# A change to a kernel

A Trainium2 kernel in raw Bass. Each change is traced through the code before it is run; then its result is given, and at the end why.

## The inputs

From the reference program:

~~~python
D_MODEL = 1024
BATCH = 1
SEQ = 1024
DEPTH = 1
DEC_BATCH = 8
DEC_SEQ = 4
PAST_LEN = 256
PAGE_SIZE = 128
HEAD_DIM = 64
W_FOX = D_MODEL // 4
W_NSA = D_MODEL // 4
W_HG = D_MODEL // 2
H_FOX = W_FOX // HEAD_DIM
H_NSA = W_NSA // HEAD_DIM
DK_HG = 128
DV_HG = 128
H_HG = W_HG // DV_HG
N_NSA_BRANCH_KV = 6
P_IN = 3 * W_FOX + H_FOX + W_NSA + N_NSA_BRANCH_KV * HEAD_DIM + 3 * H_NSA + 2 * H_HG * DK_HG + 2 * W_HG
Q_BLOCK = 128
FOX_FGATE_BIAS = 4.0
CMP_LEN = 32
CMP_STRIDE = 16
CMP_HIDDEN = 128
SLC_LEN = 64
SLC_TOPN = 16
N_LOCAL_FORCED = 2
WINDOW = 512
N_BUCKETS = 32
MAX_DIST = 128
HG_CHUNK = 64
N_EXPERTS = 16
N_GROUPS = 4
E_PER_GROUP = N_EXPERTS // N_GROUPS
TOPK = 2
D_EXPERT = 256
ALPHA = (2 * DEPTH) ** 0.25
BETA = (8 * DEPTH) ** -0.25
EPS = 1e-5
NEG = -1e30
BIG = 1e30
TINY = 1e-30
F32 = jnp.float32
kernel_name = 'hybrid_fox_nsa_hgrn2_grouped_moe_step'
~~~

The reference program's inputs, by name, type and shape:

~~~text
x_prompt: float32 [1, 1024, 1024]
x_sample: float32 [8, 4, 1024]
cache_fox_kv: float32 [1, 20, 128, 2, 4, 64]
cache_fox_logf: float32 [1, 20, 128, 4]
cache_nsa_kv: float32 [1, 20, 128, 4, 64]
state_nsa_win: float32 [1, 8, 256, 2, 64]
state_hgrn: float32 [1, 8, 4, 128, 128]
page_table: int32 [8, 2]
ln_in_g: float32 [1024]
ln_in_b: float32 [1024]
w_in: float32 [1, 1024, 3472]
b_in: float32 [1, 3472]
hg_lb_logits: float32 [1, 512]
hg_norm_g: float32 [1, 128]
nsa_cmp_w1: float32 [1, 2, 32, 64, 128]
nsa_cmp_w2: float32 [1, 2, 128, 64]
nsa_cmp_pe: float32 [1, 2, 32, 64]
rel_bias_table: float32 [32, 4]
w_out: float32 [1, 1024, 1024]
ln1_g: float32 [1, 1024]
ln1_b: float32 [1, 1024]
router_w: float32 [1024, 16]
router_bias: float32 [16]
exp_w1: float32 [1, 16, 1024, 256]
exp_w3: float32 [1, 16, 1024, 256]
exp_w2: float32 [1, 16, 256, 1024]
ln2_g: float32 [1, 1024]
ln2_b: float32 [1, 1024]
~~~

## The kernel

This version passes the check below. Parts that the changes do not touch are left out, as marked.

~~~python
import math
from contextlib import ExitStack
import numpy as np
import concourse.bass as bass
from concourse import mybir
F32 = mybir.dt.float32
I32 = mybir.dt.int32
ALU = mybir.AluOpType
ACT = mybir.ActivationFunctionType
AXX = mybir.AxisListType.X
P = 128
D = 1024
NC = D // P
# ... lines 14 to 22 left out
NE, FE = 16, 256
HR = 64
HALVES = NE + (2 * NTOK - NE) // HR
SEG = HALVES // 4
TILES = HALVES // 2
SLOTS = HALVES * HR
NLIM = -(-NTOK // HR)
assert HALVES == 4 * SEG
# ... lines 31 to 56 left out
def shape_constants():
    parts, at = [], 0
# ... lines 59 to 66 left out
    put("ident", np.eye(P))
# ... lines 68 to 95 left out
    put("limits", np.tile(np.where(np.arange(NLIM) > 0, np.arange(NLIM) * float(HR), -1.0), (P, 1)))
# ... lines 97 to 104 left out
    for n, m_ in enumerate(LEVELS):
# ... lines 106 to 121 left out
        self.sems, self.count, self.at = {}, {}, {}
# ... lines 123 to 133 left out
class Engine:
# ... lines 135 to 138 left out
    def at(self, event):
        key, n = self.ev.known[event] if self.ev.known else ("counting", 1)
        return self.ev.sem(key), n
# ... lines 142 to 144 left out
        self.last = self.key
# ... lines 146 to 148 left out
    def free(self, ring):
        n, depth = self.jobs.get(ring, -1) + 1, len(self.banks[ring])
        return self.at(("drained", ring, n - depth) if n >= depth else "ident_in")
    def emptied(self, ring):
        return self.at(("drained", ring, self.jobs[ring]))
    def bank(self, ring):
        n = self.jobs[ring] = self.jobs.get(ring, -1) + 1
        return self.banks[ring][n % len(self.banks[ring])]
# ... lines 157 to 168 left out
def program(nc, ctx, I, O_, known):
    ev = Events(nc, ctx, known)
    arena = ctx.enter_context(nc.sbuf_tensor("arena", [P, 53200], F32))
    banks = {r: [ctx.enter_context(nc.psum_tensor(f"{r}{n}", [P, 512], F32))[:, :] for n in range(4)] for r in ("vec", "act")}
    banks["turned"], banks["summed"] = banks["act"][0:3], banks["act"][3:4]
# ... lines 174 to 194 left out
    C = {n: consts[:, a:a + w] for n, (a, w) in CONST.items()}
    ident, ones = C["ident"], C["ones"]
# ... lines 197 to 211 left out
    tail = 53200 - 2 * 4096 - NC * NTOK
    z = Zone(tail)
    xT = z.take(NC * NTOK, NC)
    W = [z.take(4096, NC) for _ in range(2)]
    W_nkvg = Zone(z.at - 8192).take(NC * 400, NC)
# ... lines 217 to 229 left out
    lncol = zs.take(2 * NC, 2)
# ... lines 231 to 247 left out
    S = [[z.take(1024) for _ in range(2)] for _ in range(2)]
# ... lines 249 to 256 left out
    Wo = [Zone(attention_end + n * 4096).take(4096, NC) for n in (1, 0)]
    QN0 = Zone(attention_end).take(4 * SEQ, 4)
    assert attention_end + 4096 <= top
    zr = Zone(attention_end + NC * D)
    KC, VC, KCs, VCs, LFc = zr.take(64), zr.take(64), zr.take(120), zr.take(DB * 64, DB), zr.take(DB * NP * H, DB, NP)
    z = Zone(body + 4 * NTOK)
    X = z.take(NT * D, NT)
# ... lines 264 to 274 left out
    x1T = z.take(NC * NTOK, NC)
    Wgu = Zone(z.at - 4096).take(4 * NC * 512, 4, NC)
    z.take(3 * NC * 512)
    Wd = Zone(body - 4 * NTOK).take(4 * 2 * D, 4, 2)
    rbias, rw = zr.take(NE), zr.take(NC * 32, NC)
# ... lines 280 to 294 left out
    in_row, in_tile = zi.take(2 * NT * HR, 2 * NT), zi.take(2 * NT * HALVES, 2 * NT)
    zi.take(8 * TILES)
    rcmp = zi.take(HALVES * NE, HALVES)
    hid, hT = [zx.take(FE) for _ in range(2)], [zx.take(2 * P, 2) for _ in range(2)]
    eb = [zx.take(FE) for _ in range(2)]
    xg = [X[:, n, :].rearrange("p (c n) -> p c n", c=NC) for n in range(4)]
# ... lines 301 to 311 left out
    assert zx.at <= attention_end + NC * D
    zy = Zone(body + 4 * NTOK + NT * D)
    xgT = [zy.take(D, NC) for _ in range(2)]
# ... lines 315 to 323 left out
        return p[:n], p[n:n + 1], p[n + 1:]
    w_view = I["w_in"][0].rearrange("(c p) n -> p c n", p=P)
    PAIRS = [(h, i, kinds) for h in range(H) for i in range(8) for kinds in (("fox", "slc"), ("win", "cmp"))]
    def unit_keys(kind, i):
        if kind == "cmp":
            return 0, min(8 * i + 7, NCMP), 1
        first = max(0, i - 4) if kind == "win" else 0
        return first * P, (i + 1 - first) * P, i + 1 - first
    def local_blocks(i):
        blocks = range(max(0, i - 4), i + 1)
        return [[b for b in blocks if b % 2 == odd] for odd in range(2)]
    def score_chunks(i, kinds):
        if kinds[0] == "win":
            even, odd = (len(b) * P for b in local_blocks(i))
            return [(0, a, n) for a, n in ((0, even), (even, odd)) if n] + [(1, 0, unit_keys("cmp", i)[1])] * (len(kinds) - 1)
        return [(j, a, min(512, unit_keys(kind, i)[1] - a)) for a in (0, 512) for j, kind in enumerate(kinds) if a < unit_keys(kind, i)[1]]
    def bias_pieces(h, i, kind, a, n):
        first, L, _ = unit_keys(kind, i)
        if kind == "fox":
            off = min(n, i * P - a)
            whole = [(0, off, cumf[h % 2][:, a:a + off])] if off > 0 else []
            return whole + ([(n - P, P, foxdiag[h % 2][:, i, :])] if a + n == L else [])
        if kind == "cmp":
            return [(0, n, skew(strip_s[h % 2], 896 - P * i + 31, [16, n]))]
        if kind == "win":
            blocks = local_blocks(i)[a > 0]
            return [(0, n, skew(strip_w[h % 2], WIN - P * i + blocks[0] * P, [2 * P, len(blocks)], [1, P]))]
        return [(0, n, strip_s[h % 2][:, 896 - P * i + a:896 - P * i + a + n])]
    def least(i, kind, j):
        return 3 + 4 * j + sum(len(bias_pieces(0, i, kind, a, n)) for k, a, n in score_chunks(i, (kind,)))
    def score_tiles(d):
# ... lines 355 to 361 stand in the diff
            ("x0_loaded", "x1_loaded", "gu0_a_loaded", "gu1_a_loaded", "gu2_a_loaded", "gu3_a_loaded", "gu0_b_loaded", "gu1_b_loaded", "gu2_b_loaded", "gu3_b_loaded", "gu_half", "d0_loaded", "d1_loaded", "d2_loaded", "d3_loaded", "xt_filled", "xt_by_act", "xt_by_vec", "gu_filled", "exp_done",
             "silu_steps", "hidden_done", "ht_filled", "ht_done", "dn_filled", "y_left", "y_right", "y0_stored", "y1_stored")}
    x1_rows = nc.dram_tensor("x1_rows", (NTOK, D), F32, kind="Internal").ap()
    y_rows = nc.dram_tensor("y_rows", (SLOTS, D), F32, kind="Internal").ap()
    block = ctx.enter_context(nc.Block())
    def bcast(src, n):
        return bass.AP(src.tensor, src.offset, [[0, P], [1, n]])
    def after(k, n):
        return not isinstance(k, int) or k >= n
    def at_position(stream, j):
        return bass.ds(j + stream * SEG, 1)
    def load_gate_up(e, stream, expert, part, **only):
        slot, one, rows_of = (stream + 1) % 4, bass.ds(expert, 1), slice(part * D // 2, (part + 1) * D // 2)
        chunks = slice(part * NC // 2, (part + 1) * NC // 2)
        for dst, src in ((Wgu[:, slot, chunks, 0:FE], I["exp_w1"]), (Wgu[:, slot, chunks, FE:], I["exp_w3"])):
            e.dma_start(dst, src[0, one, rows_of].rearrange("e (c p) f -> p (e c) f", p=P), **only).then_inc(msem[f"gu{stream}_{'ab'[part]}_loaded"], 16)
    def load_down(e, stream, expert, **only):
        slot, one = (stream + 1) % 4, bass.ds(expert, 1)
        e.dma_start(Wd[:, slot], I["exp_w2"][0, one].rearrange("e (c p) f -> p (e c) f", p=P), **only).then_inc(msem[f"d{stream}_loaded"], 16)
    @block.sync
    def _(e):
        E = Engine(ev, e, "sync")
        xp, xs = I["x_prompt"][0], I["x_sample"].rearrange("b t d -> (b t) d")
        e.dma_start(onehot[0:33, :], I["bucket_rows"]).then_inc(*E.moved("bucket_in"))
        for t in range(NT):
            e.dma_start(X1[:rows(t), t, :], xp[t * P:(t + 1) * P] if t < 8 else xs).then_inc(*E.moved(f"x{t}_in"))
            if t == 2:
                e.dma_start(ident, I["consts"][:, 0:P]).then_inc(*E.moved("ident_in"))
                for n, name in enumerate(("ln_in_g", "ln_in_b")):
                    e.dma_start(lncol[:, n, :], I[name].rearrange("(c p) -> p c", p=P), allow_slow_non_contiguous=True).then_inc(*E.moved("lncol_in"))
        b = I["b_in"][0]
# ... lines 393 to 457 left out
        e.wait_ge(*E.at("VC ready"))
# ... lines 459 to 466 left out
        def load_wo(half, chunks):
            cols, name = slice(half * 512, half * 512 + 512), f"wo{half}_in"
            if chunks.start < 4:
                e.dma_start(Wo[half][0:64, chunks, :], wo_rows[0][:, chunks, cols]).then_inc(*E.moved(name))
                e.dma_start(Wo[half][64:128, chunks, :], wo_rows[1][:, chunks, cols]).then_inc(*E.moved(name))
            else:
                e.dma_start(Wo[half][:, chunks, :], wo_rows[2][:, chunks.start - 4:chunks.stop - 4, cols]).then_inc(*E.moved(name))
        load_wo(0, slice(0, 4))
        load_wo(0, slice(4, 8))
# ... lines 476 to 479 left out
        for h in range(2, H):
# ... lines 481 to 484 left out
            load_wo(1, slice(2 * h - 4, 2 * h - 2))
        for h in range(2, H):
            e.wait_ge(*E.at(("queries read", h)))
            load_wo(1, slice(2 * h, 2 * h + 2))
# ... lines 489 to 521 left out
        def next_gate_up(j, p):
            first, second = ((stream, expert_at(stream, j), fresh_at(stream, j)) for stream in (p, 2 + p))
            for part, read in enumerate(("gu_half", "gu_filled")):
# ... lines 525 to 535 left out
        with e.Fori(2, SEG) as j:
# ... lines 537 to 540 left out
        next_down(SEG - 1, 1)
# ... lines 542 to 547 left out
    def _(e):
        E = Engine(ev, e, "tensor")
        E.banks = banks
# ... lines 551 to 558 left out
        e.wait_ge(*E.at("ident_in"))
        def turn_normal(g):
            for t in GROUPS[g]:
                e.wait_ge(*E.at(("x normal", t)))
            for c in range(NC):
# ... lines 564 to 566 left out
                for n, t in enumerate(GROUPS[g]):
                    r = rows(t)
                    last = e.transpose(bk[:, n * P:n * P + r], X1[:r, t, c * P:(c + 1) * P], ident[:r, :r])
                last.then_inc(*E.filled(ring, ("x transposed pe", g)))
        def project(k, m, third):
# ... lines 572 to 575 left out
            for c in range(NC):
                last = mm(bk[:, 0:n], W[k % 2][:, c, m * P:(m + 1) * P], xT[:, c, a:a + n], start=c == 0, stop=c == NC - 1)
            last.then_inc(*E.filled("act", ("w_in used", k)))
        def project_values(h):
            for tiles in (range(0, 4), range(4, 8), range(8, 9)):
                e.wait_ge(*E.free("vec"))
                bk = E.bank("vec")
                for t in tiles:
                    r, o = rows(t), t % 4 * P
                    for c in range(NC):
                        last = mm(bk[:r, o:o + P], xT[:, c, t * P:t * P + r], W[h % 2][:, c, 3 * P:4 * P], start=c == 0, stop=c == NC - 1)
                last.then_inc(*E.filled("vec", ("w_in used", h)))
        def sample_tile(w, width, k):
# ... lines 589 to 591 left out
            for c in range(NC):
                for g in range(4):
                    last = mm(bk[NS * g:NS * g + NS, 0:n], xT[:, c, SEQ:], w[:, c, g * n:(g + 1) * n], start=c == 0, stop=c == NC - 1)
            last.then_inc(*E.filled("vec", ("w_in used", k)))
        def token_tile(t, w, width, k):
# ... lines 597 to 601 left out
            for c in range(NC):
                last = mm(bk[:r, 0:width], xT[:, c, t * P:t * P + r], w[:, c, 0:width], start=c == 0, stop=c == NC - 1)
# ... lines 604 to 606 left out
        for n, piece in enumerate(pieces_of(0)):
            if n < 3:
                e.wait_ge(*E.at(("xT ready", n)))
# ... lines 610 to 616 left out
        for h in range(H):
# ... lines 618 to 621 left out
            for l in range(8):
                for x in [("level q", h, l), ("level k", h, l)] if l < 7 else [("k", h), ("projected", h, 0)]:
                    e.wait_ge(*E.at(x))
                for g in range(2):
                    e.wait_ge(*E.free("vec"))
                    bk = E.bank("vec")
                    for c in range(4):
                        ch = slice((4 * g + c) * P, (4 * g + c + 1) * P)
# ... lines 630 to 639 left out
            for g in range(2):
                e.wait_ge(*E.free("act"))
                bk = E.bank("act")
                for c in range(4):
                    last = e.transpose(bk[:, c * P:(c + 1) * P], ke[:, (4 * g + c) * P:(4 * g + c + 1) * P], ident)
# ... lines 645 to 647 left out
            e.transpose(bk[:NS, 0:P], ke[:, SEQ:], ident).then_inc(*E.filled("act"))
            e.wait_ge(*E.at(("KeT", h)))
            e.wait_ge(*E.at(("V ready", h)))
# ... lines 651 to 689 left out
        def turn_keys(t):
# ... lines 691 to 693 left out
            for h in range(H):
                last = e.transpose(bk[0:64, h * P:(h + 1) * P], fkv[:, t, h * HD:(h + 1) * HD], ident)
            last.then_inc(*E.filled("act"))
        def turn_sparse_keys(t):
# ... lines 698 to 700 left out
            for n, a in enumerate((0, 64, 256 if t % 2 else 192)):
                last = e.transpose(bk[:, n * P:(n + 1) * P], nkvg[:, t, a:a + P], ident)
            last.then_inc(*E.filled("vec"))
        def turn_cached_keys(b):
            e.wait_ge(*E.free("act"))
            bk = E.bank("act")
            for n in range(4):
                last = e.transpose(bk[:, n * P:(n + 1) * P], KVT[:, b + n // NP, n % NP, :], ident)
# ... lines 709 to 716 left out
        for t in range(NT):
            token_tile(t, W_nkvg, 400, 6)
            if t == 0:
# ... lines 720 to 722 left out
                e.transpose(bk[:, 0:32], pe_sb[0:32, :], ident[0:32, 0:32]).then_inc(*E.filled("vec"))
# ... lines 724 to 740 left out
        def compressed_keys():
            e.wait_ge(*E.at(("cmp hidden", 0)))
# ... lines 743 to 745 left out
        def compressed_values():
            e.wait_ge(*E.at(("cmp hidden", 1)))
# ... lines 748 to 764 left out
        def scores(d):
            h, i, kinds = PAIRS[d]
            for j, a, n in score_chunks(i, kinds):
# ... lines 768 to 770 left out
                s = slice(0, 64) if kind == "fox" or odd else slice(64, 128)
# ... lines 772 to 780 left out
        def transposes(d):
            h, i, kinds = PAIRS[d]
            e.wait_ge(*E.at(("probs", d)))
            for j, kind in enumerate(kinds):
                _, L, nb = unit_keys(kind, i)
                for a in range(0, nb, 4):
                    e.wait_ge(*E.free("turned"))
                    bk = E.bank("turned")
                    for c in range(min(4, nb - a)):
                        n = min(P, L)
                        last = e.transpose(bk[:n, c * P:(c + 1) * P], score_tiles(d)[j][:, (a + c) * P:(a + c) * P + n], ident)
                    last.then_inc(*E.filled("turned", ("probs turned", d)))
        def values(d):
# ... lines 794 to 804 left out
            else:
                bk = E.banks["summed"][0]
# ... lines 807 to 819 left out
        e.wait_ge(*E.at("LF ready"))
        decay_rows(0)
        E.stage("attn")
        e.wait_ge(*E.at("QT ready"))
        e.wait_ge(*E.at("queries copied"))
# ... lines 825 to 827 left out
        for d in range(n + 3):
            if d == 1:
# ... lines 830 to 833 left out
                e.wait_ge(*E.at("KC ready"))
            if d == 2:
                e.wait_ge(*E.emptied("act"))
            if d == 4:
                e.wait_ge(*E.at("VC ready"))
# ... lines 839 to 852 left out
        def project_out(t, half, between=None):
            r = rows(t)
            if t == 0:
                e.wait_ge(*E.at(f"wo{half}_in"))
            e.wait_ge(*E.free("vec"))
            bk = E.bank("vec")
            for c in range(NC):
                src = oTh[:, c - 4, t * P:t * P + r] if c >= 4 else QT[:, c, t * P:t * P + r]
                last = mm(bk[:r], src, Wo[half][:, c, :], start=c == 0, stop=c == NC - 1)
# ... lines 862 to 864 left out
        def project_samples():
# ... lines 866 to 868 left out
            for c in range(NC):
                src = oTh[:, c - 4, SEQ:NTOK] if c >= 4 else oTs[:, c, :]
                for g in range(4):
                    last = mm(bk[32 * g:32 * g + 32, 0:256], src, Wo[g // 2][:, c, g % 2 * 256:g % 2 * 256 + 256], start=c == 0, stop=c == NC - 1)
            last.then_inc(*E.filled("vec"))
        def turn_sample_keys():
            e.wait_ge(*E.free("vec"))
            bk = E.bank("vec")
            for j, src in enumerate((fkv8[:NS, 0:P], fkv8[:NS, P:2 * P], nkvg8[:NS, 64:192], nkvg8[:NS, 256:384])):
                last = e.transpose(bk[:, j * NS:(j + 1) * NS], src, ident[:NS, :NS])
            last.then_inc(*E.filled("vec"))
            e.wait_ge(*E.at("sparse_keys_in"))
            for b in range(0, DB, 2):
                e.wait_ge(*E.free("act"))
                bk = E.bank("act")
                for n in range(4):
                    last = e.transpose(bk[:, n * P:(n + 1) * P], KK[:, b + n // NP, n % NP, :], ident)
                last.then_inc(*E.filled("act"))
        def turn_fox_keys():
            e.wait_ge(*E.at("fox_cache_in"))
            for b in range(DB):
                e.wait_ge(*E.free("act"))
                bk = E.bank("act")
                for c in range(2):
                    for j in range(NP):
                        last = e.transpose(bk[:, (2 * c + j) * P:(2 * c + j + 1) * P], FoxK[:, b, j, c * P:(c + 1) * P], ident)
# ... lines 895 to 912 left out
        def sample_scores():
            e.wait_ge(*E.at("sample keys"))
            e.wait_ge(*E.at("sparse keys turned"))
            e.wait_ge(*E.at("fox keys turned"))
            group = lambda b: slice(32 * (b // 2), 32 * (b // 2) + 32)
# ... lines 918 to 927 left out
            for s, slot in ((slice(64, 128), 2), (slice(0, 64), 3)):
# ... lines 929 to 940 left out
        def turn_sample_probs():
            for k in range(4):
# ... lines 943 to 945 left out
                if k < 3:
                    e.transpose(bk[:, 0:P], Ss[k][:, 0:P], ident)
                    e.transpose(bk[:, P:2 * P], Ss[k][:, P:2 * P], ident)
                    last = e.transpose(bk[:NS, 2 * P:3 * P], Ss[k][:, 2 * P:SK], ident)
                else:
                    last = e.transpose(bk[:NCMPS, 0:P], Ss[k][:, 0:NCMPS], ident)
                last.then_inc(*E.filled("act"))
        def sample_values():
# ... lines 954 to 967 left out
            for bb in range(2):
                for j in (2, 0, 1):
                    n = NS if j == 2 else P
                    for k, new, old in ((1, slice(192, 256), slice(64, 128)), (2, slice(320, 384), slice(0, 64))):
# ... lines 972 to 979 left out
        def turn_sample_sums():
# ... lines 981 to 983 left out
            for n in range(4):
                last = e.transpose(bk[:, n * P:(n + 1) * P], fox_sums[:, n * P:(n + 1) * P], ident)
# ... lines 986 to 988 left out
            e.transpose(bk[:, 0:P], sparse_sums, ident).then_inc(*E.filled("vec"))
        def turn_x1(t):
            e.wait_ge(*E.at(("x1", t)))
            r = rows(t)
            for half in range(2):
                ring = "act" if half else "vec"
                e.wait_ge(*E.free(ring))
                bk = E.bank(ring)
                for c in range(4):
                    last = e.transpose(bk[:, c * P:c * P + r], X[:r, t, (4 * half + c) * P:(4 * half + c + 1) * P], ident[:r, :r])
                last.then_inc(*E.filled(ring, ("x1 read", t)))
        def route_logits(g):
# ... lines 1001 to 1008 left out
            for c in range(NC):
                o = slice(32 * (c % 4), 32 * (c % 4) + 32)
                last = mm(bk[o, 0:n], rw[:, c, :], x1T[:, c, a:a + n], start=c < 4, stop=c >= 4)
            last.then_inc(*E.filled("act"))
        def late_logits(tiles, bk):
            for t in tiles:
# ... lines 1015 to 1017 left out
                for c in range(NC):
                    o = slice(32 * (c % 4), 32 * (c % 4) + 32)
                    last = mm(bk[o, a:a + n], rw[:, c, :], x1T[:, c, t * P:t * P + n], start=c < 4, stop=c >= 4)
            return last
        def sum_logits(g):
# ... lines 1023 to 1025 left out
            for n, t in enumerate(ROUTED[g]):
# ... lines 1027 to 1051 left out
            if t == 6:
                sum_logits(1)
        project_samples()
        project_out(7, 0)
        turn_x1(6)
        project_out(7, 1)
        turn_x1(8)
        ahead = E.jobs["act"] + 2
        e.wait_ge(*E.at(("drained", "act", ahead - len(banks["act"]))))
        late_logits((6, 8), banks["act"][ahead % len(banks["act"])])
        turn_x1(7)
        e.wait_ge(*E.free("act"))
        late_logits((7,), E.bank("act")).then_inc(*E.filled("act"))
        sum_logits(2)
        e.wait_ge(*E.at("choices"))
        e.wait_ge(*E.free("vec"))
        bk = E.bank("vec")
        n = NT * NE
        mm(bk[:, 0:n], C["before"], rm.rearrange("p t n -> p (t n)"), start=True, stop=False)
        mm(bk[:, 0:n], ones, csum[:, 0:NT, :].rearrange("p t n -> p (t n)"), start=False, stop=True)
        mm(bk[:, n:n + NE], ones, csum[:, NT, :], start=True, stop=True).then_inc(*E.filled("vec"))
        e.wait_ge(*E.free("vec"))
        bk = E.bank("vec")
        for x in range(2 * NT):
            e.wait_ge(*E.at(("rows placed", x // NT)))
            last = mm(bk[0:HR, 0:HALVES], in_row[:, x, :], in_tile[:, x, :], start=x == 0, stop=x == 2 * NT - 1)
        last.then_inc(*E.filled("vec"))
        e.wait_ge(*E.emptied("act"))
        e.wait_ge(*E.at("turns counted"))
        n = TILES * 8
        mm(order_bank[:, 0:n], C["before"], in_turn.rearrange("p k t -> p (k t)"), start=True, stop=False)
# ... lines 1083 to 1101 stand in the diff
            if after(k, 1):
                e.wait_ge(msem["hidden_done"], k)
            for part, read in enumerate(("gu_half", "gu_filled")):
                for g in range(2):
                    e.wait_ge(msem[f"gu{2 * g + p}_{'ab'[part]}_loaded"], 32 * j + 32)
                for c in range(part * NC // 2, (part + 1) * NC // 2):
                    for g in range(2):
                        o, slot = slice(HR * g, HR * g + HR), (2 * g + p + 1) % 4
                        last = mm(gu_bank[p][o], xgT[p][:, c, o], Wgu[:, slot, c, :], start=c == 0, stop=c == NC - 1)
                last.then_inc(msem[read], 1)
        def down(k, j, p):
            e.wait_ge(msem["ht_done"], k + 2)
            for g in range(2):
                e.wait_ge(msem[f"d{2 * g + p}_loaded"], 16 * j + 16)
            for half, done in enumerate(("y_left", "y_right")):
                e.wait_ge(msem[done], k + 1)
                for f in range(2):
                    for g in range(2):
                        o, slot = slice(HR * g, HR * g + HR), (2 * g + p + 1) % 4
                        last = mm(dn_bank[half][o], hT[p][:, f, o], Wd[:, slot, f, half * 512:(half + 1) * 512], start=f == 0, stop=f == 1)
                last.then_inc(msem["dn_filled"], 1)
        turn_rows(0, 0, 0)
        turn_rows(1, 1, 1)
        gate_up(0, 0, 0)
        e.wait_ge(*E.at("places known"))
        for t in range(8):
            last = mm(order_bank[:, 256:296], in_place[:, t, :], ordered[:, t].rearrange("p v n -> p (v n)"), start=t == 0, stop=t == 7)
        last.then_inc(*E.done("order known"))
        def two_tiles(i, odd):
            turn_rows(2 * i + 2, 0, 0 if odd else 2)
            turn_hidden(2 * i, 0)
            gate_up(2 * i + 1, i, 1)
            down(2 * i, i, 0)
            turn_rows(2 * i + 3, 1, 1 if odd else 3)
            turn_hidden(2 * i + 1, 1)
            gate_up(2 * i + 2, i + 1, 0)
            down(2 * i + 1, i, 1)
        two_tiles(0, False)
        with e.Fori(0, SEG // 2 - 1) as i:
            two_tiles(2 * i + 1, True)
            two_tiles(2 * i + 2, False)
        turn_hidden(TILES - 2, 0)
        gate_up(TILES - 1, SEG - 1, 1)
        down(TILES - 2, SEG - 1, 0)
        turn_hidden(TILES - 1, 1)
        down(TILES - 1, SEG - 1, 1)
    @block.scalar
    def _(e):
        E = Engine(ev, e, "scalar")
        E.banks = banks
        act = e.activation
        def roots(g):
            r = rstd[:, GROUPS[g][0]:GROUPS[g][-1] + 1]
            e.wait_ge(*E.at(("variances", "ln0", g)))
            act(r, r, ACT.Sqrt).then_inc(*E.done(("rstd", "ln0", g)))
        def turned(g, rings=("vec", "act")):
            a, n = GROUPS[g][0] * P, sum(rows(t) for t in GROUPS[g])
            for c in range(NC):
                if c == 6 and g < 2:
                    roots(g + 1)
                ring = "act" if c % 2 else "vec"
                if ring in rings:
                    e.wait_ge(*E.full(ring))
                    bk = E.job(ring)
                    act(xT[:, c, a:a + n], bk[:, 0:n], ACT.Identity, bias=lncol[:, 1, c:c + 1], scale=lncol[:, 0, c:c + 1]).then_inc(*E.drained(ring, ("xT ready", g)))
        def transposed(dst, tag, tiles=range(NT)):
            for t in tiles:
                r = rows(t)
                e.wait_ge(*E.full("act"))
                bk = E.job("act")
                e.copy(dst[:, 4:8, t * P:t * P + r], bk.rearrange("p (c n) -> p c n", c=4)[:, :, 0:r]).then_inc(*E.drained("act", tag))
        E.stage("ln0")
        e.wait_ge(*E.at(("eps", 0)))
        act(rstd[:, 0:1], eps_col, ACT.Sqrt).then_inc(*E.done("root table"))
        roots(0)
# ... lines 1177 to 1182 left out
        turned(0)
        turned(1)
        e.wait_ge(*E.at("bcol_in"))
        E.stage("hgrn")
        def projected(k, m, third):
# ... lines 1188 to 1199 left out
            last.then_inc(*E.drained("act", "QT ready"))
# ... lines 1201 to 1207 left out
        for n, piece in enumerate(pieces_of(0)):
            projected(*piece)
            if n == 0:
                turned(2, ("act",))
# ... lines 1212 to 1214 left out
        for h in range(H):
# ... lines 1216 to 1220 left out
            if h == H - 1:
                e.wait_ge(*E.at("bcolq ready"))
# ... lines 1223 to 1238 left out
            for g in range(2):
                e.wait_ge(*E.full("act"))
                bk = E.job("act")
                e.copy(KeT[:, 4 * g:4 * g + 4, :], bk.rearrange("p (c n) -> p c n", c=4)).then_inc(*E.drained("act"))
            e.wait_ge(*E.full("act"))
            bk = E.job("act")
            e.copy(KeT[:NS, 8, :], bk[:NS, 0:P]).then_inc(*E.drained("act", ("KeT", h)))
            if h < H - 1:
                softplus(h + 1)
            for a, n in CHUNKS:
                e.wait_ge(*E.full("act"))
                bk = E.job("act")
                e.copy(oraw[:, a:a + n], bk[:, 0:n]).then_inc(*E.drained("act"))
# ... lines 1252 to 1265 left out
        for t in range(8):
            e.wait_ge(*E.full("act"))
            bk = E.job("act")
            e.copy(KT[0:64, :, t * P:(t + 1) * P], bk[0:64].rearrange("p (c n) -> p c n", c=4)).then_inc(*E.drained("act", "KT by act"))
        for b in range(0, DB, 2):
# ... lines 1271 to 1273 left out
            for kv in range(2):
                turned = bk[64 * kv:64 * kv + 64].rearrange("p (w r two) -> p two r w", r=8, two=2)
                for odd in range(2):
                    last = e.copy(tokens2[64 * odd:64 * odd + 64, kv, :, at:at + PAST // 8], turned[:, odd])
# ... lines 1278 to 1286 left out
        e.wait_ge(*E.at("QT ready"))
        for h in range(H):
            e.copy(QN0[0:64, h, :], QT[64:128, h, :]).then_inc(*E.done("queries copied"))
# ... lines 1290 to 1294 left out
        def compressed_keys():
            e.wait_ge(*E.full("act"))
            bk = E.job("act")
            e.copy(KC[64:128, 0:NCMP], bk[64:128, 0:NCMP]).then_inc(*E.done())
            e.copy(KCs[64:128, :], bk[64:128, NCMP:HALF_GELU]).then_inc(*E.drained("act", "KC ready"))
# ... lines 1300 to 1302 left out
        def sums(d):
# ... lines 1304 to 1306 left out
            e.copy(QT[:, h, i * P:(i + 1) * P], bk[:, 0:P]).then_inc(*E.done(("sums copied", d)))
        for it in range(n + 3):
# ... lines 1309 to 1314 left out
            if 0 <= d < n:
                h, i, kinds = PAIRS[d]
                for j, kind in enumerate(kinds):
                    _, L, nb = unit_keys(kind, i)
                    w = min(P, L)
                    for a in range(0, nb, 4):
                        k = min(4, nb - a)
                        e.wait_ge(*E.full("turned"))
                        bk = E.job("turned")
                        if d >= 2:
                            e.wait_ge(*E.at(("values", d - 2)))
                        e.copy(turned_tiles(d)[j][:w, a:a + k, :], bk[:w, 0:k * P].rearrange("p (c n) -> p c n", c=k)).then_inc(*E.drained("turned", ("pt", d, j)))
            if it >= 4 and it % 2 == 0:
                sums(it - 3)
            if it < n:
                h, i, kinds = PAIRS[it]
                for j, kind in enumerate(kinds):
                    _, L, _ = unit_keys(kind, i)
# ... lines 1333 to 1342 left out
        def sparse_keys_turned():
            for b in range(0, DB, 2):
                e.wait_ge(*E.full("act"))
                bk = E.job("act")
                e.copy(KK[:, b:b + 2].rearrange("p b j n -> p (b j n)"), bk).then_inc(*E.drained("act", "sparse keys turned"))
        def fox_keys_turned():
            for b in range(DB):
                e.wait_ge(*E.full("act"))
                bk = E.job("act")
                e.copy(FoxK[:, b].rearrange("p j n -> p (j n)"), bk).then_inc(*E.drained("act", "fox keys turned"))
# ... lines 1353 to 1357 left out
        def sample_probs_turned():
            for k in range(4):
                e.wait_ge(*E.full("act"))
                bk = E.job("act")
                if k < 3:
                    e.copy(PTs[k][:, 0:2, 0:P], bk[:, 0:2 * P].rearrange("p (c n) -> p c n", c=2)).then_inc(*E.done())
                    e.copy(PTs[k][:NS, 2, 0:P], bk[:NS, 2 * P:3 * P]).then_inc(*E.drained("act"))
                else:
                    e.copy(PTs[k][:NCMPS, 0, 0:P], bk[:NCMPS, 0:P]).then_inc(*E.drained("act", "sample PT"))
        def logit_parts(g):
# ... lines 1368 to 1370 left out
            e.copy(parts[:, 0:n], bk[:, 0:n]).then_inc(*E.drained("act", ("logit parts", g)))
# ... lines 1372 to 1380 left out
                last = act(rs[:NS, 8, :], bk[:NS, full * NE:n * NE], ACT.Exp, scale=-1.0)
            last.then_inc(*E.drained("act", ("router exp", g)))
        def deviation_of(t):
            e.wait_ge(*E.at(("variance", "ln1", t)))
            act(rstd[:rows(t), t:t + 1], rstd[:rows(t), t:t + 1], ACT.Sqrt).then_inc(*E.done(("deviation", "ln1", t)))
        for t in SERVED[:-1]:
            if t == 1:
                sparse_keys_turned()
            if t == 2:
                fox_keys_turned()
                sample_exps()
            if t == 4:
                sample_probs_turned()
            if t == 5:
                transposed(x1T, ("x1T by act", 0), ROUTED[0])
            if t == 6:
                logit_parts(0)
                router_exp(0)
                transposed(x1T, ("x1T by act", 1), ROUTED[1])
                logit_parts(1)
                router_exp(1)
            rstd_of("ln1", t)
            if t == 8:
                transposed(x1T, ("x1T by act", 6), [6])
                act(spare[:, 0:1], eps_col, ACT.Sqrt).then_inc(*E.done())
        deviation_of(7)
        act(spare[:, 1:2], eps_col, ACT.Exp).then_inc(*E.done())
        transposed(x1T, ("x1T by act", 8), [8])
        transposed(x1T, ("x1T by act", 7), [7])
        logit_parts(2)
        router_exp(2)
        def rows_turned(k, b):
# ... lines 1413 to 1419 stand in the diff
                e.wait_ge(msem["hidden_done"], k)
# ... lines 1421 to 1427 stand in the diff
        gate_exp(0, 0)
        def deviation(n):
            r = P if n < 8 else NS
            e.wait_ge(*E.at(("variance", "ln2", n)))
            act(rstd[:r, n:n + 1], mv[:r, n, 1:2], ACT.Sqrt, bias=eps_out[:r]).then_inc(*E.done(("deviation", n)))
        def first_weighed(n):
            r, weight = (P, order_c[:, 0, n:n + 1]) if n < 8 else (NS, c12[:NS, 0, n:n + 1])
            e.wait_ge(*E.at(("gathered", n)))
            act(pair[n][0][:r], pair[n][0][:r], ACT.Copy, scale=weight).then_inc(*E.done(("first weighed", n)))
        def two_tiles(i):
            for b in range(2):
                k = 2 * i + 1 + b
                rows_turned(k + 1, b)
                hidden_turned(k - 1, b)
                if isinstance(k, int) and k >= FIRST + 3:
                    deviation(k - FIRST - 3)
                gate_exp(k, 1 - b)
                if isinstance(k, int) and k >= FIRST + 2:
                    first_weighed(k - FIRST - 2)
        two_tiles(0)
        with e.Fori(1, FIRST // 2 + 1) as i:
            two_tiles(i)
        for i in range(FIRST // 2 + 1, TILES // 2 - 1):
            two_tiles(i)
        hidden_turned(TILES - 2, 0)
        deviation(TILES - FIRST - 4)
        gate_exp(TILES - 1, 1)
        first_weighed(TILES - FIRST - 3)
        hidden_turned(TILES - 1, 1)
        deviation(TILES - FIRST - 3)
        for n in range(TILES - FIRST - 2, NT):
# ... lines 1459 to 1461 left out
    def _(e):
        E = Engine(ev, e, "vector")
        E.banks = banks
        tt, ts, stt, cp = e.tensor_tensor, e.tensor_scalar, e.scalar_tensor_tensor, e.tensor_copy
# ... lines 1466 to 1475 left out
        for g, tiles in enumerate(GROUPS):
            for t in tiles:
                r = rows(t)
                e.wait_ge(*E.at(f"x{t}_in"))
                for half in range(2):
                    e.bn_stats(stats[:r, t, 6 * half:6 * half + 6], X1[:r, t, 512 * half:512 * half + 512]).then_inc(*E.done())
# ... lines 1482 to 1508 left out
        for c in range(0, NC, 2):
# ... lines 1510 to 1525 left out
        ts(bcolq[:, 0, :], bcolq[:, 0, :], HD ** -0.5, None, ALU.mult).then_inc(*E.done("bcolq ready"))
# ... lines 1527 to 1529 left out
        for h in range(H):
# ... lines 1531 to 1557 left out
            for l in range(10):
# ... lines 1559 to 1568 left out
                if l == 1:
# ... lines 1570 to 1576 left out
                    tt(V[:NS, 8, :], bk[:NS, 0:P], b_v[:NS, h * P:(h + 1) * P], ALU.add).then_inc(*E.drained("vec", ("V ready", h)))
# ... lines 1578 to 1625 left out
        for t in range(NT):
# ... lines 1627 to 1629 left out
            if t == 8:
                for g in range(4):
                    s, o = slice(NS * g, NS * g + NS), slice(g * P, (g + 1) * P)
                    ins = tt(fkv8[:NS, o], bk[s, 0:P], b_fkv[s, o], ALU.add)
                    ins.then_inc(*(E.done() if g < 3 else E.drained("vec", ("fkv", t), "fkv ready")))
                continue
            tt(fkv[:, t, :], bk[:r], b_fkv[:r], ALU.add).then_inc(*E.drained("vec", ("fkv", t), "fkv ready"))
        e.memset(tmp9, 0.0).then_inc(*E.done())
        def pairs_of(bk, n, at):
            for kv in range(2):
                turned = bk[64 * kv:64 * kv + 64, 0:n].rearrange("p (w r two) -> p two r w", r=8, two=2)
                for odd in range(2):
                    last = cp(tokens2[64 * odd:64 * odd + 64, kv, :, at // 16:(at + n) // 16], turned[:, odd])
                    last.then_inc(*E.done(*([("pairs by vec", kv)] if odd else [])))
        def sparse_keys_turned(t):
# ... lines 1645 to 1648 left out
            s = slice(0, 64) if t % 2 else slice(64, 128)
            cp(KW[s, t // 2 * P:(t // 2 + 1) * P], bk[s, 2 * P:3 * P]).then_inc(*E.drained("vec", "KT by vec"))
        for t in range(NT):
# ... lines 1652 to 1654 left out
            if t == 8:
                for g in range(4):
                    s, o = slice(NS * g, NS * g + NS), slice(g * 100, g * 100 + 100)
                    ins = tt(nkvg8[:NS, o], bk[s, 0:100], b_nkvg[s, o], ALU.add)
                    ins.then_inc(*(E.done() if g < 3 else E.drained("vec", ("nkvg", t), "nkvg ready")))
                sparse_keys_turned(t - 2)
                continue
            tt(nkvg[:, t, :], bk[:r, 0:400], b_nkvg[:r], ALU.add).then_inc(*E.drained("vec", ("nkvg", t), "nkvg ready"))
# ... lines 1663 to 1671 left out
        e.wait_ge(*E.at("nkvg ready"))
# ... lines 1673 to 1680 left out
        stt(LF, tmp9[:, :, 0:4], 0.0, LF, ALU.min, ALU.subtract).then_inc(*E.done("LF ready"))
# ... lines 1682 to 1684 left out
        for n, g in enumerate((1, 2, 0)):
# ... lines 1686 to 1703 left out
        def gelu_outer(kv):
# ... lines 1705 to 1711 left out
            tt(x, x, u, ALU.mult).then_inc(*E.done(("cmp hidden", kv)))
        def compressed_values():
# ... lines 1714 to 1718 left out
            cp(VCs[:NCMPS], bk[:NCMPS].rearrange("p (b d) -> p b d", b=DB)).then_inc(*E.drained("vec", "VC ready"))
# ... lines 1720 to 1732 left out
        def scores(d):
            h, i, kinds = PAIRS[d]
            sm_ = small[:, d % 4]
            if d >= 4:
                e.wait_ge(*E.at(("probs turned", d - 4)))
# ... lines 1738 to 1742 left out
            for j, a, n in score_chunks(i, kinds):
# ... lines 1744 to 1747 left out
                for x, (o, w, bias) in enumerate(pieces):
# ... lines 1749 to 1759 left out
        def normalise(d):
# ... lines 1761 to 1767 left out
            for j, kind in enumerate(kinds):
                s = score_tiles(d)[j][:, 0:unit_keys(kind, i)[1]]
                ts(s, s, sm_[:, 2 + j:3 + j], None, ALU.mult).then_inc(*E.done(("probs", d)))
        def add_halves(d):
# ... lines 1772 to 1774 left out
            e.wait_ge(*E.at(("sums copied", d)))
# ... lines 1776 to 1798 left out
        def sample_operands():
# ... lines 1800 to 1802 left out
            for h in range(H):
                s = slice(64 * (h % 2), 64 * (h % 2) + 64)
                q = QTs[:, h, :].rearrange("p (b q) -> p b q", q=DS)
                cp(skew(QSall[s, h // 2, :], 4 * h, [16, DB], [1, DS]), q[0:64]).then_inc(*E.done())
                for s in (slice(0, 64), slice(64, 128)):
# ... lines 1808 to 1867 left out
        def sample_outputs():
            e.wait_ge(*E.full("vec"))
            bk = E.job("vec")
            for h in range(H):
                s = slice(64 * (h % 2), 64 * (h % 2) + 64)
# ... lines 1873 to 1882 left out
        def add_residual(t, half):
            r = rows(t)
            x = X[:r, t, half * 512:(half + 1) * 512]
# ... lines 1886 to 1890 left out
            e.bn_stats(stats[:r, t, 6 * half:6 * half + 6], x).then_inc(*E.done())
        def add_sample_residual():
# ... lines 1893 to 1899 left out
            for half in range(2):
                e.bn_stats(stats[:NS, 8, 6 * half:6 * half + 6], X[:NS, 8, 512 * half:512 * half + 512]).then_inc(*E.done())
# ... lines 1902 to 1928 left out
        def route(tiles):
            o, n = slice(tiles[0], tiles[-1] + 1), len(tiles)
# ... lines 1931 to 2012 left out
        step(ts(cnt, cnt, float(HR), None, ALU.mult))
        tt(slot, bk[:, 0:NT * NE].rearrange("p (t n) -> p t n", n=NE), cnt.unsqueeze(1).to_broadcast(b3), ALU.add).then_inc(*E.drained("vec"))
        e.wait_ge(*E.own())
        for n, r in enumerate((r1, r2)):
# ... lines 2017 to 2021 left out
        for dst, whole, op, by in ((tile_of, tile_int, ALU.logical_shift_right, 6), (row_of, row_int, ALU.bitwise_and, HR - 1)):
            step(ts(whole, i18, by, None, op))
            step(cp(dst, whole))
        for n in range(2):
            x = slice(n * NT, (n + 1) * NT)
            for dst, width, at in ((in_tile, HALVES, tile_of), (in_row, HR, row_of)):
# ... lines 2028 to 2034 left out
        cp(row_token[0:HR], bk[0:HR, 0:TILES]).then_inc(*E.done())
        cp(row_token[HR:P], bk[0:HR, TILES:HALVES]).then_inc(*E.drained("vec", "row tokens"))
        e.wait_ge(*E.own())
        for n in ("hidden_done", "ht_done", "y_left", "y_right"):
            e.sem_inc(msem[n], 1)
        step(ts(over_turn, tile_of, float(SEG), 1.0 - 2 * SEG, ALU.is_ge, ALU.mult))
        step(stt(turn, tile_of, 2.0, over_turn, ALU.mult, ALU.add))
        for limit, less in ((2 * SEG, 2 * SEG + 1), (3 * SEG, 2 * SEG - 1)):
            step(ts(over_turn, tile_of, float(limit), -float(less), ALU.is_ge, ALU.mult))
            step(tt(turn, turn, over_turn, ALU.add))
        step(tt(last_turn, turn[:, 0:8], turn[:, NT:NT + 8], ALU.max))
        e.memset(marks, 1.0).then_inc(*E.done())
        e.wait_ge(*E.own())
        e.memset(skew(marks, 0, [8, TILES]), 0.0).then_inc(*E.done())
        step(ts(over_turn, tile_of, 2.0 * SEG, float(HR), ALU.is_ge, ALU.mult))
        step(stt(over_turn, turn, float(P), over_turn, ALU.mult, ALU.add))
        step(tt(turn_slot, over_turn, row_of, ALU.add))
        step(cp(i18, turn_slot))
        slots = turn_slot.rearrange("p (n t) -> p n t", n=2)
        w = [P, TILES, 8]
        step(tt(in_turn, C["iota"][:, 0:TILES].unsqueeze(2).to_broadcast(w), last_turn.unsqueeze(1).to_broadcast(w), ALU.is_equal))
        step(e.tensor_tensor_scan(upto.rearrange("p k t -> p (k t)"), marks, in_turn.rearrange("p k t -> p (k t)"), 0.0, ALU.mult, ALU.add))
        step(tt(before_it, upto, in_turn, ALU.subtract), "turns counted")
        tn = [P, HALVES, NE]
        step(tt(rcmp, cum.unsqueeze(1).to_broadcast(tn), C["iota"][:, 0:HALVES].unsqueeze(2).to_broadcast(tn), ALU.is_le))
        step(e.tensor_reduce(ek, rcmp, AXX, ALU.add))
        step(ts(ek, ek, NE - 1.0, None, ALU.min))
        step(cp(ek_int, ek))
        step(tt(change[:, 1:], ek[:, 1:], ek[:, 0:HALVES - 1], ALU.not_equal))
        step(cp(change_int[:, 1:], change[:, 1:]), "changes known")
        def rows_turned(k, b):
# ... lines 2066 to 2072 stand in the diff
            ts(eb[b], eb[b], 1.0, None, ALU.add).then_inc(msem["silu_steps"], 1)
            e.wait_ge(msem["silu_steps"], 3 * k + 1)
            e.reciprocal(eb[b], eb[b]).then_inc(msem["silu_steps"], 1)
            e.wait_ge(msem["silu_steps"], 3 * k + 2)
            tt(eb[b], eb[b], g, ALU.mult).then_inc(msem["silu_steps"], 1)
            e.wait_ge(msem["silu_steps"], 3 * k + 3)
            tt(hid[b], eb[b], u, ALU.mult).then_inc(msem["hidden_done"], 1)
        def output(k, b, buffer):
            rows_ = xg[buffer].rearrange("p c n -> p (c n)")
            if after(k, 2):
                e.wait_ge(msem[f"y{b}_stored"], 8 * k - 8 * b)
            for half, done in enumerate(("y_left", "y_right")):
                e.wait_ge(msem["dn_filled"], 2 * k + 1 + half)
                stt(ysb[b][:, half, :], rows_[:, half * 512:half * 512 + 512], ALPHA, dn_bank[half], ALU.mult, ALU.add).then_inc(msem[done], 1)
        def places():
            w = [P, TILES, 8]
            e.wait_ge(*E.at("turns summed"))
            step(cp(totals, order_bank[:, TILES * 8:TILES * 9]))
            step(e.tensor_tensor_scan(starts, ones[:, 0:TILES], totals, 0.0, ALU.mult, ALU.add))
            step(tt(starts, starts, totals, ALU.subtract))
            step(tt(before_it, order_bank[:, 0:TILES * 8].rearrange("p (k t) -> p k t", t=8), starts.unsqueeze(2).to_broadcast(w), ALU.add))
            step(tt(before_it, before_it, in_turn, ALU.mult))
            step(e.tensor_reduce(place, before_it.rearrange("p k t -> p t k"), AXX, ALU.add))
            step(cp(place_int, place))
            step(ts(tile8_int, place_int, 7, None, ALU.logical_shift_right))
            step(ts(row8_int, place_int, P - 1, None, ALU.bitwise_and))
            step(cp(place_tile, tile8_int))
            step(cp(place_row, row8_int))
            w = [P, 8, P]
            step(tt(in_place, C["iota"].unsqueeze(1).to_broadcast(w), place_row.unsqueeze(2).to_broadcast(w), ALU.is_equal))
            w = [P, 8, 8]
            for v, column in enumerate((C["token_id"], slots[:, 0], slots[:, 1], c12[:, 0], c12[:, 1])):
# ... lines 2105 to 2110 left out
        def weighed_sum(n):
# ... lines 2112 to 2116 left out
            for half in range(2):
                e.bn_stats(stats[:r, n, 6 * half:6 * half + 6], b[:, 512 * half:512 * half + 512]).then_inc(*E.done())
# ... lines 2119 to 2130 left out
        for n, r in enumerate((r1, r2)):
# ... lines 2132 to 2139 left out
        e.wait_ge(*E.at("order known"))
        step(cp(order_int, order_bank[:, 256:280].rearrange("p (v n) -> p v n", v=3)))
        step(cp(order_c, order_bank[:, 280:296].rearrange("p (v n) -> p v n", v=2)), "order ready")
        def two_tiles(i, odd):
            for b in range(2):
                k = 2 * i + 1 + b
                rows_turned(k + 1, b)
                if isinstance(k, int) and k >= FIRST + 3:
                    norm(k - FIRST - 3)
                silu(k, 1 - b)
                output(k - 1, b, 2 * odd + b)
                if isinstance(k, int) and k >= FIRST + 2:
                    weighed_sum(k - FIRST - 2)
        two_tiles(0, False)
        with e.Fori(0, FIRST // 4) as i:
            two_tiles(2 * i + 1, True)
            two_tiles(2 * i + 2, False)
        for i in range(FIRST // 2 + 1, TILES // 2 - 1):
            two_tiles(i, i % 2 == 1)
# ... lines 2159 to 2168 left out
    def _(e):
        E = Engine(ev, e, "gpsimd")
# ... lines 2171 to 2196 left out
        e.wait_ge(*E.at("fkv ready"))
        e.wait_ge(*E.at("nkvg ready"))
        e.wait_ge(*E.at("LF ready"))
# ... lines 2200 to 2209 left out
        for d, (h, i, kinds) in enumerate(PAIRS):
# ... lines 2211 to 2227 left out
        def fetch(k):
            e.indirect_dma_start(xg[k % 4].rearrange("p c n -> p (c n)"), None, x1_rows,
                                 bass.IndirectOffsetOnAxis(ap=row_token[:, k % 2 * SEG + k // 2:k % 2 * SEG + k // 2 + 1], axis=0)).then_inc(msem[f"x{k % 2}_loaded"], 16)
# ... lines 2231 to 2248 left out
        for k in range(TILES):
            if k + 2 < TILES:
                e.wait_ge(msem["xt_filled"], 2 * k + 2)
# ... lines 2252 to 2254 left out
            if k == FIRST + 1:
                e.wait_ge(*E.at("order ready"))
# ... lines 2257 to 2293 left out
~~~

## The check

Each version is built for the chip and then run in the instruction-level simulator with its race detector on. The run must end, and the outputs must be finite and agree with the reference within bounds. A version can fail by a data race, a semaphore race, a deadlock, NaN or inf, wrong values, a read of memory that it has not written, or a refusal by the build. The simulator fills memory that was never written with NaN and refuses most reads of bytes that still belong to an earlier tile.

## Change 1, to the kernel above

~~~diff
--- before.py
+++ after.py
@@ -355,7 +355,8 @@
         return Sw[d // 2 % 2] if d % 2 else S[d // 2 % 2]
     def turned_tiles(d):
         return PTw if d % 2 else PT
-    xt_bank, ht_bank = (banks["act"][0], banks["vec"][0]), banks["act"][1]
+    xt_bank, ht_bank = (banks["act"][0], banks["vec"][0]), (banks["act"][1][:, 0:P], banks["act"][3][:, 3 * P:])
+    row_halves = slice(0, HR), slice(HR, P)
     gu_bank, dn_bank = (banks["vec"][1], banks["vec"][2]), (banks["act"][2], banks["vec"][3])
     order_bank = banks["act"][3]
     msem = {n: ctx.enter_context(nc.semaphore(f"moe_{n}")) for n in
@@ -1083,19 +1084,26 @@
         mm(order_bank[:, 0:n], ones, before_it.rearrange("p k t -> p (k t)"), start=False, stop=True)
         mm(order_bank[:, n:n + TILES], ones, upto[:, :, 7], start=True, stop=True).then_inc(*E.done("turns summed"))
         def turn_rows(k, b, buffer):
-            e.wait_ge(msem[f"x{b}_loaded"], 8 * k - 8 * b + 16)
+            loaded, turned = (n if isinstance(n, int) else e.snap(n) for n in (8 * k - 8 * b + 16, k))
+            e.wait_ge(*E.at("ident_in"))
+            e.wait_ge(msem[f"x{b}_loaded"], loaded)
             if after(k, 1):
-                e.wait_ge(msem["xt_by_act"], k)
-                e.wait_ge(msem["xt_by_vec"], k)
-            for half in range(2):
-                for c in range(4):
-                    last = e.transpose(xt_bank[half][:, c * P:(c + 1) * P], xg[buffer][:, 4 * half + c, :], ident)
-                last.then_inc(msem["xt_filled"], 1)
+                e.wait_ge(msem["xt_by_act"], turned)
+                e.wait_ge(msem["xt_by_vec"], turned)
+            for c in range(NC):
+                for half, r in enumerate(row_halves):
+                    last = e.transpose(xt_bank[half][:, c * HR:(c + 1) * HR], xg[buffer][r, c, :], ident[r, r])
+                    if c == NC - 1:
+                        last.then_inc(msem["xt_filled"], 1)
         def turn_hidden(k, b):
-            e.wait_ge(msem["hidden_done"], k + 2)
-            e.wait_ge(msem["ht_done"], k + 1)
-            e.transpose(ht_bank[:, 0:P], hid[b][:, 0:P], ident)
-            e.transpose(ht_bank[:, P:2 * P], hid[b][:, P:2 * P], ident).then_inc(msem["ht_filled"], 1)
+            hidden, copied = (n if isinstance(n, int) else e.snap(n) for n in (k + 2, k + 1))
+            e.wait_ge(*E.at("ident_in"))
+            e.wait_ge(msem["hidden_done"], hidden)
+            e.wait_ge(msem["ht_done"], copied)
+            for f in range(2):
+                for half, r in enumerate(row_halves):
+                    last = e.transpose(ht_bank[half][:, f * HR:(f + 1) * HR], hid[b][r, f * P:(f + 1) * P], ident[r, r])
+            last.then_inc(msem["ht_filled"], 1)
         def gate_up(k, j, p):
             e.wait_ge(msem["xt_by_act"], k + 1)
             e.wait_ge(msem["xt_by_vec"], k + 1)
@@ -1413,7 +1421,7 @@
             e.wait_ge(msem["xt_filled"], 2 * k + 1)
             if after(k, 2):
                 e.wait_ge(msem["gu_filled"], k - 1)
-            e.copy(xgT[b][:, 0:4, :], xt_bank[0].rearrange("p (c n) -> p c n", c=4)).then_inc(msem["xt_by_act"], 1)
+            e.copy(xgT[b][:, :, 0:HR], xt_bank[0].rearrange("p (c n) -> p c n", c=NC)).then_inc(msem["xt_by_act"], 1)
         def gate_exp(k, b):
             e.wait_ge(msem["gu_filled"], k + 1)
             if after(k, 1):
@@ -1421,7 +1429,9 @@
             act(eb[b], gu_bank[b][:, 0:FE], ACT.Exp, scale=-1.0).then_inc(msem["exp_done"], 1)
         def hidden_turned(k, b):
             e.wait_ge(msem["ht_filled"], k + 1)
-            e.copy(hT[b], ht_bank[:, 0:2 * P].rearrange("p (c n) -> p c n", c=2)).then_inc(msem["ht_done"], 1)
+            for half, r in enumerate(row_halves):
+                last = e.copy(hT[b][:, :, r], ht_bank[half].rearrange("p (c n) -> p c n", c=2))
+            last.then_inc(msem["ht_done"], 1)
         e.wait_ge(*E.at("row tokens"))
         rows_turned(0, 0)
         rows_turned(1, 1)
@@ -2066,7 +2076,7 @@
             e.wait_ge(msem["xt_filled"], 2 * k + 2)
             if after(k, 2):
                 e.wait_ge(msem["gu_filled"], k - 1)
-            cp(xgT[b][:, 4:8, :], xt_bank[1].rearrange("p (c n) -> p c n", c=4)).then_inc(msem["xt_by_vec"], 1)
+            cp(xgT[b][:, :, HR:], xt_bank[1].rearrange("p (c n) -> p c n", c=NC)).then_inc(msem["xt_by_vec"], 1)
         def silu(k, b):
             g, u = gu_bank[b][:, 0:FE], gu_bank[b][:, FE:]
             e.wait_ge(msem["exp_done"], k + 1)
~~~

### Trace

1. The diff, hunk by hunk.
- Hunk 1: `ht_bank` becomes a pair, `banks["act"][1][:, 0:P]` and `banks["act"][3][:, 3 * P:]`; `row_halves` is rows 0:64 and 64:128. `banks["act"][3]` is also `order_bank`.
- Hunk 2: `turn_rows` and `turn_hidden` transpose 64-row halves with `ident[r, r]`; wait values pass through `e.snap`; a wait on `"ident_in"` is added; `xt_filled` is raised on the two `c == NC - 1` transposes, `ht_filled` on the last of four.
- Hunk 3: ScalarE copies `xt_bank[0]` to `xgT[b][:, :, 0:HR]`.
- Hunk 4: ScalarE `hidden_turned` makes two copies, with `ht_done` on the second.
- Hunk 5: VectorE copies `xt_bank[1]` to `xgT[b][:, :, HR:]`.

2. Shapes in `turn_rows`. Input `xg[buffer][r, c, :]` is [64, 128], `ident[r, r]` is [64, 64], and the output is [128, 64] at columns `c * 64`. For c = 0..7 the columns run 0:64 to 448:512, exactly one bank per half. Input and identity start on the same partition, 0 or 64, and `ident[64:128, 64:128]` is an identity block of `np.eye(P)`. The Trainium skill, "TensorE: Matmul & The Clock Gate", allows row positions 0/32/64/96 taken from the operands' start partition. Both operands are fp32 in SBUF, the output fp32 in PSUM.

3. Values. Bank `half` holds feature chunk c of rows `r` at `c * 64 + n`. The rearrange with `c=NC` gives [128, 8, 64], matching `xgT[b][:, :, 0:HR]` and `[:, :, HR:]`. `gate_up` reads `xgT[p][:, c, o]` with `o` 0:64 or 64:128 after both `xt_by_act` and `xt_by_vec` reach k + 1. For the hidden tile, `ht_bank[half]` is 128 columns (384:512 for half 1), f at 0:64 and 64:128, copied as [128, 2, 64] to `hT[b][:, :, r]`. `down` reads `hT[p][:, f, o]`. Every column read is written first.

4. Do two row tiles write one bank? The Trainium skill, "PSUM — Partial Sum Buffer", says different row tiles must not access one bank at once. Half 0 goes to act0 or act1, half 1 to vec0 or act3, so pairs within a function are apart. Across functions, act3 gets `turn_hidden` half 1 and the full-height `order_bank` matmuls. The `"order known"` matmuls precede `two_tiles(0, False)`, whose `turn_rows(2)` puts 16 transposes between them and the first act3 transpose. They write columns 256:296, against 384:512.

5. Counts of `xt_filled`. Each tile still adds 2. The TensorE page states that matmuls start and end in program order. At c = 7, half 0 raises the count to 2k + 1, after all eight act0 writes; half 1 raises it to 2k + 2. ScalarE waits for 2k + 1 and reads act0 while only the vec0 transpose may remain. VectorE and the GpSimd `fetch` loop wait for 2k + 2. For k = 0 these are 1 and 2, for k = 5 they are 11 and 12. Bank reuse in tile k waits for `xt_by_act >= k` and `xt_by_vec >= k`, the copies of tile k − 1.

6. `ht_done` on the second copy only. It starts at 1 from `e.sem_inc(msem[n], 1)`; `hidden_turned(k)` raises it to k + 2. `turn_hidden(k + 1)` waits for k + 2 and `down(k)` for k + 2. Does the increment cover the first copy, from act1? The PSUM page states that the ScalarE queue is strict FIFO and that an attached update fires on completion; the two copies have the same shape and touch disjoint bytes. Whether the detector credits the earlier copy is not stated in the Trainium skill, so this stays a lesser doubt. Overwriting `hT[b]` follows `ht_filled >= k + 1`, raised after `down(k - 2)` in TensorE order.

7. `e.snap`. At `two_tiles(0, False)` the values are Python ints and pass unchanged. Inside `Fori`, k = 2·(2i + 1) + 2 gives, for i = 0, `loaded` = 8·4 + 16 = 48 and `turned` = 4, the former expressions. How `snap` treats an expression is not printed; no verdict rests on it. The `"ident_in"` wait was met at the head of the TensorE program.

8. The new sharing of act3. VectorE reads `order_bank` in `places()` (columns 0 to `TILES * 9`) and after `e.wait_ge(*E.at("order known"))`:
`step(cp(order_int, order_bank[:, 256:280]...))` and `step(cp(order_c, order_bank[:, 280:296]...), "order ready")`.
TensorE now writes act3 columns 384:512 on all 128 partitions in `turn_hidden(0, 0)`, and ScalarE reads them in `hidden_turned(0, 0)`. The PSUM page states that two engines on one bank and quadrant collide even at disjoint columns, reads against reads included.

9. Is `places()` ordered before the write? `in_place` is made in `places()` after its bank reads; TensorE waits for `"places known"` before the order matmuls, and `turn_hidden(0, 0)` comes later. The signalling line (2105 to 2110) is left out, but the matmuls consume `in_place`, which puts those reads first.

10. Are the `order_int` and `order_c` copies ordered before it? After `"order known"`, TensorE runs `turn_rows(2, 0, 2)`, waiting for `x0_loaded >= 32`, `xt_by_act >= 2`, `xt_by_vec >= 2`. Then `turn_hidden(0, 0)` waits for `hidden_done >= 2` and `ht_done >= 1`.
- `ht_done >= 1` is met by the early `sem_inc`.
- `hidden_done >= 2` comes from `silu(0, 0)`; `xt_by_vec >= 2` from VectorE's `rows_turned(1, 1)`.
- VectorE's `two_tiles(0, False)` begins at k = 1 with `rows_turned(2, 0)` and `silu(1, 1)`, and it is defined directly after the two copies. No call stands between the copies and it. So `rows_turned(0)`, `rows_turned(1)` and `silu(0)` come before the copies, in the left-out lines 2119 to 2139.
- `x0_loaded >= 32` is `fetch(2)`, issued at k = 0 of the GpSimd loop after `xt_filled >= 2`; its `"order ready"` wait comes only at `k == FIRST + 1`.
- The printed TensorE code has no wait on `"order ready"`.
Every wait before `turn_hidden(0, 0)` is therefore met by events earlier than the copies. The first VectorE event after them that TensorE awaits is `xt_by_vec >= 3`, in `turn_rows(3, ...)`, after `turn_hidden(0, 0)`. The transposes into act3 and VectorE's two reads of act3 have no ordering between them.

11. ScalarE side. `hidden_turned(0, 0)` waits only for `ht_filled >= 1`, preceded by `rows_turned(2, 0)` on `xt_filled >= 5` and `gu_filled >= 1`. None follows the VectorE copies, so its act3 read is unordered with them as well. From `turn_hidden(1, 1)` on, `hidden_done >= 3` comes from `silu(1, 1)`, after the copies.

12. Weighing. Shapes, values and counts hold (steps 2 to 5, 7). The missing order of step 10 exists on every schedule and is met at the first hidden tile: a TensorE write and VectorE reads in bank act3. In time the copies probably finish during the 16 transposes of `turn_rows(2)`, so a detector that judges by bytes or by actual overlap might let it through. Step 6 is a smaller risk of the same class, a refusal over `snap` smaller still. The forecast is a PSUM bank conflict on act3.

Verdict before the run: it fails with a data race (chance of passing: 35 in 100).

### Result

The version failed with a data race.

~~~text
PsumBankConflict: PSUM bank conflict (core 0): PE WRITE(act3) and the earlier DVE READ(act3) both use PSUM bank 7, partitions 0-31, and nothing orders them: the earlier instruction is DVE instruction #1554 and engine PE is only synchronized with DVE instructions through #1553.
Prior Instruction I-11261 : DVE TensorCopy wait:S[p5_by_tensor]>=73 out=[dt.int32@arena_set+47555:[[53200, 128], [1, 24]]] in=[dt.float32@act3_set+256:[[512, 128], [1, 24]]]  update:S[p5_by_vector]++1
Current Instruction I-6538 :  PE Matmult out=[dt.float32@act3_set+384:[[512, 128], [1, 64]]] in=[dt.float32@arena_set+3404864:[[53200, 64], [1, 64]], dt.float32@arena_set+3448741:[[53200, 64], [1, 128]]] start_tensor_calc=True stop_tensor_calc=True is_transpose=True tile_size=(64, 128) tile_position=(64, 0) 
~~~

## Trying a fix

Step 10 found this: the PE write at act3+384 is the first half-1 transpose of `turn_hidden(0, 0)`; DVE #1554, reading 24 columns at act3+256, is the `order_int` copy. A repair must hold that transpose until both copies end, which "order ready" signals.

~~~diff
--- before.py
+++ after.py
@@ -1099,4 +1099,6 @@
             hidden, copied = (n if isinstance(n, int) else e.snap(n) for n in (k + 2, k + 1))
             e.wait_ge(*E.at("ident_in"))
+            if not after(k, 1):
+                e.wait_ge(*E.at("order ready"))
             e.wait_ge(msem["hidden_done"], hidden)
             e.wait_ge(msem["ht_done"], copied)
~~~

Tile 0 now follows both VectorE copies, and ScalarE follows through `ht_filled`; later tiles inherit the order, since act3 has no further printed VectorE reader. A deadlock is unlikely: PE is already synchronized through #1553, and #1554 needs only the earlier order matmuls. The remaining risk is the single `ht_done` increment covering two ScalarE copies, or a fault inside the loops that the first one hid. Chance of passing: 82 in 100.

The patched version passed the check.

The simulator passed the patched version, which was not run on a chip. The run confirms that waiting for "order ready" orders tile 0's act3 transposes after the VectorE copies without a deadlock. This cures the fault and keeps the whole change. It also holds back tile 0's half-0 transposes into act1, which had no conflict with the copies. That "order ready" covers both copies rests on `step`, whose definition is left out; the passing run bears it out. The same wait before `two_tiles(0, False)` would hold `turn_rows(2, 0, 2)` back too.

## Why change 1 failed

The deciding rule is in the message and in the Trainium skill, "PSUM — Partial Sum Buffer": two engines may not use one bank and quadrant unordered, even at disjoint columns.

The `order_bank` copies stand in the kernel before the change too. There `ht_bank` was `banks["act"][1]`, and no printed TensorE line wrote act3 after `"order known"`.

On a chip, an overlap in time raises `PSUM_COLLISION` and gives colliding readers wrong data, here the indices in `order_int`; whether they overlap is not run.

The trace in hindsight. Step 10 decided it, and the message names that pair. Step 10 inferred that VectorE's `rows_turned(0)`, `rows_turned(1)` and `silu(0)` precede the copies in left-out lines; the message agrees, since PE is synchronized through the instruction before the copy. Step 9 named a left-out signalling line but did not rest on it, since the order matmuls consume `in_place`. Step 12's timing of the copies was a guess.

Step 12's doubt is settled: the checker judges by bank and ordering, not by bytes. Step 6's doubt is settled for the simulator only, as the patched version keeps `ht_done` on the second copy and passes. Step 11's ScalarE read is ordered by the new wait through `ht_filled >= 1`. Step 7's doubt is settled for the simulator too: the patched version keeps `e.snap` inside `Fori`.

To carry over. When a change adds an access to spare columns of a PSUM bank that is already in use, list every other engine's access to the same bank and quadrants. Check that each of them is ordered before or after the new access, since disjoint columns do not keep them apart.
